# A change to a kernel

A Trainium2 kernel in raw Bass. Each change is traced through the code before it is run; then its result is given, and at the end why.

## The inputs

From the reference program:

~~~python
D_MODEL = 1024
BATCH = 1
SEQ = 1024
DEPTH = 1
CTX_LEN = 256
GRID_W = 64
N_MOD = 6
EPS = 1e-6
GLA_HEADS = 4
GLA_DK = 64
GLA_DV = 128
GLA_LR = 16
GLA_TAU = 16.0
GLA_CHUNK = 64
ML_HEADS = 4
ML_DH = 128
ML_CHUNK = 64
CONV_K = 3
N_GROUPS = 4
EXP_PER_GROUP = 8
N_EXPERTS = N_GROUPS * EXP_PER_GROUP
TOP_K = 2
D_EXPERT = 512
MOE_BLOCK = 128
GLA_QK_W = GLA_HEADS * GLA_DK
GLA_V_W = GLA_HEADS * GLA_DV
ML_W = ML_HEADS * ML_DH
MIX_W = GLA_V_W + ML_W
IN_SPLITS = (GLA_QK_W, GLA_QK_W, GLA_V_W, GLA_V_W, 2 * GLA_LR, 2 * ML_W, ML_W, ML_W, 2 * ML_HEADS, 2 * ML_HEADS)
IN_W = sum(IN_SPLITS)
MIX_WIDTH = 512
N_BRANCH = 4
MLA_HEADS = 8
QK_NOPE = 64
QK_ROPE = 32
V_HEAD = 64
Q_LORA = 384
KV_LORA = 256
ROPE_THETA = 10000.0
Q_BLOCK = 128
POOL_WINDOWS = (2, 4, 8, 16)
POOL_GROUP = MIX_WIDTH // 4
SSD_HEADS = 8
SSD_HEADDIM = 64
SSD_GROUPS = 2
SSD_STATE = 64
SSD_CHUNK = 128
CONV_WIDTH = 4
SSD_XBC = SSD_HEADS * SSD_HEADDIM + 2 * SSD_GROUPS * SSD_STATE
LRU_BLOCKS = 8
def setup_inputs(seed=0):
    out = dict(first_inputs(seed))
    for name, value in second_inputs(seed + 1).items():
        if name != "x":
            out[name + "_2"] = value
    return out
def setup_inputs(seed=0):
    import zlib
    import numpy as np
    out = dict(_drawn_inputs(seed))
    spreads = {}
    factors = {'ml_conv_b': 8.0,
     'ml_i_b': 8.0,
     'ml_norm_g': 3.014,
     'router_group_b': 3.49,
     'router_expert_b': 4.253,
     'q_norm_2': 8.0,
     'kv_norm_2': 8.0,
     'ssd_conv_b_2': 48.168,
     'ssd_d_2': 39.336,
     'lru_conv_b_2': 12.986,
     'lru_b_a_2': 200.0,
     'lru_b_i_2': 64.0,
     'g_ple_2': 200.0,
     'pool_scale_2': 5.961,
     'ssd_dt_bias_2': 64.0,
     'ssd_a_log_2': 8.0,
     'ssd_norm_2': 8.0,
     'lru_w_a_2': 2.925,
     'g_mlp_2': 3.628}
    for name, (base, spread) in spreads.items():
        noise = np.random.default_rng([zlib.crc32(name.encode()), seed]).standard_normal(out[name].shape)
        drawn = base * np.exp(spread * noise) if base else spread * noise
        out[name] = __import__('jax').numpy.asarray(drawn.astype(out[name].dtype))
    for name, factor in factors.items():
        out[name] = (out[name] * factor).astype(out[name].dtype)
    return out
~~~

## The kernel

This version passes the check below. Parts that the changes do not touch are left out, as marked.

~~~python
import math
from contextlib import ExitStack
import numpy as np
import concourse.bass as bass
from concourse import mybir
F32 = mybir.dt.float32
I32 = mybir.dt.int32
F32R = mybir.dt.float32r
U32 = mybir.dt.uint32
ALU = mybir.AluOpType
ACT = mybir.ActivationFunctionType
AX = mybir.AxisListType
P = 128
D = 1024
KD = D // P
SEQ, CTX = 1024, 256
TOT = CTX + SEQ
EPS = 1e-6
CH = 128
NCC, NCX = CTX // CH, SEQ // CH
NCH = NCC + NCX
GRID_W = 64
NEG = -1e30
BANK = 512
NE, NG, EG, DE = 32, 4, 8, 512
# ... lines 26 to 38 left out
    def sb(self, name, shape, dt=F32):
        return self.stack.enter_context(self.nc.sbuf_tensor(f"{self.name}_{name}", shape, dt, align_bytes=ALIGN if dt == F32R else 32))
    def ps(self, name, shape=(P, BANK)):
        return self.stack.enter_context(self.nc.psum_tensor(f"{self.name}_{name}", list(shape), F32))
    def sem(self, name):
        self.used.append(self.nc.alloc_semaphore(f"{self.name}_{name}"))
        return self.used[-1]
    def sems(self, name, n):
        return [self.sem(f"{name}{i}") for i in range(n)]
class Steps:
    def __init__(self, eng, sem, n=0):
        self.eng, self.sem, self.n = eng, sem, n
    def then(self, ins):
        ins.then_inc(self.sem, 1)
        self.n = self.n + 1
        self.eng.wait_ge(self.sem, self.n)
# ... lines 55 to 96 left out
ML_H, ML_D = 4, 128
ORDER = [list(range(NCH)), list(range(NCC - 1, -1, -1)) + list(range(NCH - 1, NCC - 1, -1))]
# ... lines 99 to 102 left out
class Head:
    NT, SLABS, RING = 2 * KD, 4, 3
    PIECES = [(0, BANK), (BANK, BANK), (2 * BANK, CTX)]
    def __init__(self, nc, s, q, A, C, hh, hl, banks):
        self.nc, self.A, self.C, self.h, self.mod = nc, A, C, (hh, hl), C["mod"]
        self.cs, self.bias = s.sb("cs", [P, KD, 2]), s.sb("bias", [P, 6 * KD])
        self.x = q.sb("x", [P, KD, TOT])
        self.w, self.rows = [q.sb(f"w{j}", [P, 4 * BANK]) for j in range(self.RING)], q.sb("rows", [2, self.NT * P])
# ... lines 111 to 113 left out
        self.pm, self.ps, self.slab = banks[0], banks[1:4], banks[4:8]
# ... lines 115 to 118 left out
        self.moved, self.turned = s.sem("h_moved"), s.sem("h_turned")
# ... lines 120 to 134 left out
        S = self.nc.scalar
# ... lines 136 to 157 left out
        mm_ = self.nc.tensor.matmul
# ... lines 159 to 171 left out
            mm = self.nc.tensor.transpose(self.pm[:, 2 * n:2 * n + 2], self.rows[:, n * P:(n + 1) * P], self.C["ident"][0:2, 0:2])
        mm.then_inc(self.turned, 1)
    def vector(self, dve):
        V, st = self.nc.vector, Steps(dve, self.own)
# ... lines 176 to 229 left out
class Inputs:
    def __init__(self, nc, s, A, R, hh, hl, banks):
        self.nc, self.A, self.R, self.h, self.banks = nc, A, R, (hh, hl), banks
# ... lines 233 to 237 left out
        self.filled, self.begun, self.taken, self.rounded, self.turned, self.placed = (
            s.sem("z_" + n) for n in ("filled", "begun", "taken", "rounded", "turned", "placed"))
        self.w_in, self.split, self.used, self.stored = s.sems("w_in", 2), s.sems("split", 2), s.sems("used", 2), s.sems("z_stored", 3)
        self.made = self.moved = 0
        self.first = len(self.pieces) - sum(map(sum, MEMORY_FILLS))
        self.bank = [i % 3 if i < self.first else i % 2 for i in range(len(self.pieces))]
        self.modulated, self.reduced, self.biased = s.sem("z_modulated"), s.sem("z_reduced"), s.sem("z_biased")
        self.quarters = self.sums = 0
        self.rows = [i for i, p in enumerate(self.pieces) if Z_V <= p[0] < Z_MQK or Z_MV <= p[0] < Z_G]
# ... lines 247 to 270 left out
    def multiply(self, pe, count=1):
        for i in range(self.made, min(self.made + count, len(self.pieces))):
            n, a, m, last = self.pieces[i]
            j = n % 2
            pe.wait_ge(self.split[j], n // 2 + 1)
            earlier = [x for x in range(i) if self.bank[x] == self.bank[i]]
            if earlier:
                pe.wait_ge(self.taken, earlier[-1] + 1)
            if n == 0:
                self.head.ready(pe, i)
            out = self.banks[self.bank[i]][:, 0:m]
            for k in range(KD):
                part = slice(k * P, (k + 1) * P)
                mm = product3(self.nc, out, (self.high[j][:, part], self.low[j][:, part]), (self.h[0][:, k, a:a + m], self.h[1][:, k, a:a + m]), k == 0, k == KD - 1)
            mm.then_inc(self.used[j] if last else self.begun, 1)
            self.made += 1
    def rest(self, i):
        return self.A["ada_w"][Head.SLABS + i // 4][:, i % 4 * D:(i % 4 + 1) * D]
    def modulate(self, dve, count):
        for i in range(self.quarters, min(self.quarters + count, N_REST)):
            n, s = N_Z + i, i // 4
            dve.wait_ge(self.w_in[n % 2], 16 * (n // 2 + 1))
            if i % 4 == 0 and s >= 2:
                dve.wait_ge(self.reduced, s - 1)
            for x in range(2):
                k, w, acc = i % 4 * 2 + x, self.raw[n % 2][:, x * BANK:(x + 1) * BANK], self.acc[s % 2][:]
                dve.wait_ge(self.modulated, 2 * i + x)
                if k == 0:
                    self.nc.vector.tensor_scalar(acc, w, self.head.cs[:, k, 0:1], None, ALU.mult).then_inc(self.modulated, 1)
                else:
                    self.nc.vector.scalar_tensor_tensor(acc, w, self.head.cs[:, k, 0:1], acc, ALU.mult, ALU.add).then_inc(self.modulated, 1)
            self.quarters += 1
# ... lines 303 to 309 left out
    def bias(self, dve, out):
# ... lines 311 to 313 left out
    def arrived(self, eng, i):
        n, a, m, last = self.pieces[i]
# ... lines 316 to 319 left out
    def take(self, act, count, to=None):
        S = self.nc.scalar
        for i in range(self.moved, min(self.moved + count, len(self.pieces))):
            n, a, m, last = self.pieces[i]
            src = self.banks[self.bank[i]][:, 0:m]
            self.arrived(act, i)
            if i in self.slot:
                use = [x for x in self.slot if self.slot[x] == self.slot[i] and x < i]
                if use and max(use) in self.rows:
                    act.wait_ge(self.turned, self.rows.index(max(use)) + 1)
                if use and max(use) in self.out:
                    act.wait_ge(self.stored[self.slot[i]], 16 * sum(x in self.out for x in use))
                S.activation(self.ob[self.slot[i]][:, 0:m], src, ACT.Copy).then_inc(self.taken, 1)
            else:
                dst = to(n, a, m)
                for x, (d, lo, hi) in enumerate(dst):
                    ins = S.activation(d, src[:, lo:hi] if len(d.shape) == 2 else src[:, lo:hi].rearrange("p (r c) -> p r c", c=GRID_W), ACT.Copy)
                ins.then_inc(self.taken, 1)
            self.moved += 1
    def store(self, sp, n):
        for i, (tile, a, m, last) in enumerate(self.pieces):
            if tile == n:
                sp.wait_ge(self.taken, i + 1)
                sp.dma_start(self.R["z_g"][self.gate_of(n)][:, a - CTX:a - CTX + m], self.ob[self.slot[i]][:, 0:m]).then_inc(self.stored[self.slot[i]], 16)
    def turn(self, pe, bank, ident):
        x = self.turns
        i = self.rows[x]
        n, a, m, last = self.pieces[i]
# ... lines 348 to 354 left out
    def place(self, act, bank, v):
        x = self.places
        n, a, m, last = self.pieces[self.rows[x]]
        head = n - Z_V if n < Z_MQK else n - Z_MV
        act.wait_ge(self.turned, x + 1)
        self.nc.scalar.activation(v[:, a // P:(a + m) // P, head, 0:P], bank[:, 0:m].rearrange("p (c t) -> p c t", t=P), ACT.Copy).then_inc(self.placed, 1)
        self.places += 1
class Embedding:
    UNITS = 2 * KD
    def __init__(self, nc, s, A, R, Z, hs, mem):
        self.nc, self.A, self.R, self.Z, self.mem, self.raw = nc, A, R, Z, mem, mem.emb_raw
        self.high, self.low = ([hs[:, x, k, 0:D] for k in range(4)] for x in range(2))
        self.arrived, self.rounded, self.split, self.made, self.taken = (s.sem("e_" + n) for n in ("arrived", "rounded", "split", "made", "taken"))
        self.stored = s.sems("e_stored", 3)
        self.multiplied = self.moved = 0
# ... lines 370 to 376 stand in the diff
                pool.wait_ge(self.split, i)
            pool.dma_start(raw if i < 2 else raw.rearrange("p (n c) -> p n c", n=4), part).then_inc(self.arrived, 16)
            if i == 0:
                self.Z.arrived(pool, len(self.Z.pieces) - 1)
            pool.wait_ge(self.arrived, 16 * (i + 1))
# ... lines 382 to 384 left out
    def multiply(self, pe, count):
        for m in range(self.multiplied, min(self.multiplied + count, self.UNITS)):
            n, c = divmod(m, 2)
            if m == 0:
                pe.wait_ge(self.split, 4)
                pe.wait_ge(self.Z.taken, len(self.Z.pieces))
            if m >= 2:
                pe.wait_ge(self.taken, m - 1)
            cut = slice(c * BANK, (c + 1) * BANK)
            for k in range(2):
                w = slice((n % 4 * 2 + k) * P, (n % 4 * 2 + k + 1) * P)
                x = 2 + n // 4
                mm = product3(self.nc, self.Z.banks[m % 2][:], (self.high[x][:, w], self.low[x][:, w]), (self.high[k][:, cut], self.low[k][:, cut]), k == 0, k == 1)
            mm.then_inc(self.made, 1)
            self.multiplied += 1
    def take(self, act, count):
        for m in range(self.moved, min(self.moved + count, self.UNITS)):
            n, c = divmod(m, 2)
            j = m % 3
            if m < 3:
                act.wait_ge(self.Z.stored[j], 16 * sum(self.Z.slot[i] == j for i in self.Z.out))
            else:
                act.wait_ge(self.stored[j], 16 * (m // 3))
            act.wait_ge(self.made, m + 1)
            self.nc.scalar.activation(self.Z.ob[j][:], self.Z.banks[m % 2][:], ACT.Copy).then_inc(self.taken, 1)
            act.wait_ge(self.taken, m + 1)
            act.dma_start(self.R["pw"][n][:, c * BANK:(c + 1) * BANK], self.Z.ob[j][:]).then_inc(self.stored[j], 16)
            self.moved += 1
# ... lines 413 to 415 left out
class GridConv:
    TILES, QUERIES, ROWS = 8, 4, SEQ // GRID_W
    def __init__(self, nc, s, q, A, R, w, b):
        self.nc, self.A, self.R, self.w, self.b = nc, A, R, w, b
# ... lines 420 to 422 left out
        self.consts, self.zeroed, self.summed, self.own, self.gated, self.stored = (
            s.sem("c_" + n) for n in ("consts", "zeroed", "summed", "own", "gated", "stored"))
        self.steps = 0
# ... lines 426 to 441 left out
        V, j, rows = self.nc.vector, n % 2, self.ROWS
        st = Steps(dve, self.own, self.steps)
# ... lines 444 to 458 left out
        self.steps = st.n
    def gate(self, act, n):
        act.wait_ge(self.summed, n + 1)
        cut = slice(0 if n >= self.QUERIES else CTX, TOT)
# ... lines 463 to 465 left out
class Linear:
# ... lines 467 to 471 left out
        self.nc, self.A, self.R, self.Z, self.pa, self.pk, self.pst, self.C = nc, A, R, Z, pa, pk, pst, C
# ... lines 473 to 479 left out
            self.state, self.mid, self.o = t.sb("state", [P, 4, GLA_DV]), t.sb("mid", [P, 4, GLA_DV]), t.sb("o", [P, 2, GLA_H, GLA_DV])
# ... lines 481 to 504 left out
        V, st = self.nc.vector, Steps(dve, self.own)
# ... lines 506 to 545 left out
        S, u = self.nc.scalar, self.u
# ... lines 547 to 551 left out
        S, g, u, f = self.nc.scalar, self.g, self.u, self.f
# ... lines 553 to 569 left out
    def span(self, n, d):
        return slice(ORDER[d][n] * CH, (ORDER[d][n] + 1) * CH)
    def step_tensor(self, pe, n, fills):
        mm_, pa, pk, pst = self.nc.tensor.matmul, self.pa, self.pk, self.pst
# ... lines 574 to 576 left out
        if i >= 0:
            if i:
                pe.wait_ge(self.o_taken, 2 * i)
            for d in range(2):
                for h in range(GLA_H):
                    r, at = slice(64 * (h % 2), 64 * (h % 2) + 64), (2 * d + h // 2) * CH
# ... lines 583 to 586 left out
            mm = self.nc.tensor.transpose(pk[:, q * CH:(q + 1) * CH], self.qk[q // 2][:, 2 + q % 2, self.span(n, q // 2)], self.C["ident"][:])
        mm.then_inc(self.kt_done, 1)
        self.Z.multiply(pe, fills[0])
        if i >= 0:
            pe.wait_ge(self.masked, i * 2 + 2)
            pe.wait_ge(self.mid_done, i + 1)
            for d in range(2):
                for h in range(GLA_H):
                    r, at = slice(64 * (h % 2), 64 * (h % 2) + 64), (2 * d + h // 2) * CH
# ... lines 596 to 605 left out
    def step_vector(self, dve, n, between):
        V = self.nc.vector
        st = Steps(dve, self.own, self.done + 3 * n)
# ... lines 609 to 627 left out
        V.tensor_tensor(self.state[:], self.state[:], self.mid[:], ALU.add).then_inc(self.stated, 1)
        dve.wait_ge(self.stated, n + 2)
    def kt_scalar(self, act, n):
        act.wait_ge(self.kt_done, n + 1)
        act.wait_ge(self.stepped, n)
        self.nc.scalar.activation(self.kt[:], self.pk[:].rearrange("p (q t) -> p q t", t=CH), ACT.Copy).then_inc(self.kt_taken, 1)
    def o_scalar(self, act, n):
# ... lines 635 to 637 left out
        act.wait_ge(self.o_done, i + 1)
        if i:
            act.wait_ge(self.o_stored, 32 * i)
        for x in range(2):
            self.nc.scalar.activation(self.o[:, :, x::2, :], self.pa[:, x].rearrange("p (d h e) -> p d h e", d=2, h=2), ACT.Copy).then_inc(self.o_taken, 1)
        act.wait_ge(self.o_taken, 2 * i + 2)
        for d in range(2):
            at = self.chunk(n, d) - NCC
            act.dma_start(self.R["og"][d, at * CH:(at + 1) * CH, :], self.o[:, d].rearrange("p h e -> p (h e)")).then_inc(self.o_stored, 16)
    def over(self, eng):
        eng.wait_ge(self.o_stored, 32 * NCX)
        eng.wait_ge(self.conv.stored, 16 * self.conv.TILES)
        eng.wait_ge(self.stated, NCH + 1)
class Memory:
    W = ML_D + 1
    def __init__(self, nc, s, q, A, R, Z, banks, C, earlier):
# ... lines 654 to 677 stand in the diff
        sp.wait_ge(self.zeroed, 2)
        for d in range(2):
            r = slice(32 * d, 32 * d + 4)
            sp.dma_start(self.ig[r, :], self.R["z_small"][4 * d:4 * d + 4, :]).then_inc(self.got, 16)
            sp.dma_start(self.fg[r, :], self.R["z_small"][32 + 4 * d:36 + 4 * d, :]).then_inc(self.got, 16)
        sp.dma_start(self.ib[:], self.A["ml_i_b"]).then_inc(self.got, 16)
        sp.dma_start(self.fb[:], self.A["ml_f_b"]).then_inc(self.got, 16)
    def gates_vector(self, dve):
        V, st = self.nc.vector, Steps(dve, self.own)
        ig, fg, t, unit = self.ig, self.fg, self.t, self.unit
        self.earlier.over(dve)
        V.memset(self.v[:, :, :, ML_D:], 1.0).then_inc(self.fourth, 1)
        V.memset(ig[:], 0.0).then_inc(self.zeroed, 1)
        V.memset(fg[:], 0.0).then_inc(self.zeroed, 1)
        st.then(V.memset(unit[:], 1.0))
        dve.wait_ge(self.got, 96)
        st.then(V.tensor_scalar(fg[:], fg[:], self.fb[:], None, ALU.add))
        st.then(V.scalar_tensor_tensor(t[:], fg[:], -1.0, fg[:], ALU.mult, ALU.min))
        dve.wait_ge(self.exped, 2)
        st.then(V.scalar_tensor_tensor(fg[:], fg[:], 0.0, t[:], ALU.min, ALU.subtract))
        seg = [[(slice(0, 4), slice(0, TOT), None)],
               [(slice(32, 36), slice(CTX - 1, None, -1), None), (slice(32, 36), slice(TOT - 1, CTX - 1, -1), 0)]]
        st.then(V.memset(t[:], 0.0))
        for d in range(2):
            for r, c, first in seg[d]:
                st.then(V.tensor_tensor_scan(out=t[r, c], data0=unit[r, c], data1=fg[r, c],
                                             initial=0.0 if first is None else t[r, 0:1], op0=ALU.mult, op1=ALU.add))
        st.then(V.tensor_scalar(ig[:], ig[:], self.ib[:], None, ALU.add))
        st.then(V.tensor_tensor(ig[:], ig[:], t[:], ALU.subtract))
        st.then(V.memset(fg[:], 0.0))
        for d in range(2):
            for r, c, first in seg[d]:
                st.then(V.tensor_tensor_scan(out=fg[r, c], data0=ig[r, c], data1=ig[r, c],
# ... lines 711 to 721 stand in the diff
        S.activation(self.t[:], self.t[:], ACT.Exp).then_inc(self.exped, 1)
# ... lines 723 to 733 stand in the diff
            n = min(8, 2 * NCH - 8 * b)
            for j in range(n):
# ... lines 736 to 765 stand in the diff
            if n in REDUCED:
# ... lines 767 to 779 stand in the diff
                    pe.wait_ge(self.q_in[d], i + 1)
# ... lines 781 to 812 stand in the diff
            act.dma_start(self.R["om"][d, self.late(n, d), :], self.o[:, d].rearrange("p h e -> p (h e)")).then_inc(self.stored[d], 16)
    def vector(self, dve):
        V, H, W = self.nc.vector, ML_H, self.W
        heads = lambda x: x.rearrange("p (h t) -> p h t", h=H)
        three = lambda x: x[:, 0:3 * W].rearrange("p (h t) -> p h t", t=W)
# ... lines 818 to 862 stand in the diff
                dve.wait_ge(self.den_read, 3 * i + 3)
                st.then(V.scalar_tensor_tensor(self.den[:], self.den[:], -1.0, self.den[:], ALU.mult, ALU.max))
                for d in range(2):
                    st.then(V.tensor_tensor(self.den[:, d], self.den[:, d], self.cols[:, NCH + ORDER[d][n], d], ALU.max))
                st.then(V.reciprocal(self.den[:], self.den[:]))
                for d in range(2):
                    if i:
# ... lines 870 to 891 stand in the diff
        pa, pk, pst = s.ps("pa", [P, 2, BANK]), s.ps("pk"), s.ps("pst", [P, 2, BANK])
        blank = s.sb("blank", [P, P])
        Z = Inputs(nc, s, A, R, hs[:, 0], hs[:, 1], [s.ps(f"z{j}") for j in range(3)])
        constants = Linear.constants(s)
        with Stage(nc, "hd") as q:
# ... lines 897 to 899 left out
        with Stage(nc, "ml") as q:
            mem = Memory(nc, s, q, A, R, Z, [pa[:, 0], pa[:, 1], pst[:, 0], pst[:, 1], pk[:], Z.banks[2][:]], C, lin)
        mem.emb = emb = Embedding(nc, s, A, R, Z, hs, mem)
        turned = [pst[:, 0], pst[:, 1]]
        lin_v = lin.v[:].rearrange("p c (h e) -> p c h e", h=GLA_H)
        with nc.Block() as block:
            @block.sync
            def _(sp):
# ... lines 908 to 912 left out
                for n in range(N_Z):
# ... lines 914 to 916 left out
                    if n == 2:
                        sp.wait_ge(C["blanked"], 1)
                        sp.dma_start(R["yrows"][NE * SLOT:NBLK * SLOT, :].rearrange("(p b) (x n) -> p (b x) n", p=P, n=P),
                                     blank[:].unsqueeze(1).broadcast_to([P, KD * (NBLK - NE), P])).then_inc(C["cleared"], 16)
                        sp.dma_start(R["slots"].rearrange("(p b c) n -> p b (c n)", p=P, b=10),
                                     blank[:, 0:80].bitcast(I32).unsqueeze(1).broadcast_to([P, 10, 80])).then_inc(C["cleared"], 16)
# ... lines 923 to 1026 left out
class Bridge:
    H, NO, NW, NB, NT, NU = 8, 3, 3, 2, 3, 2 * KD
    def __init__(self, nc, A, R, C):
        self.nc, self.A, self.R, self.C, self.mod = nc, A, R, C, C["mod"]
# ... lines 1031 to 1039 left out
        self.rows_in = [m.sb(f"rows_in{j}", [P, D]) for j in range(2)]
# ... lines 1041 to 1045 left out
        self.hot, self.both, self.cum = s.sb("hot", [P, NCX, 2, NE]), s.sb("both", [P, NCX, NE]), s.sb("cum", [P, NCX, NE])
# ... lines 1047 to 1081 left out
        A, R = self.A, self.R
# ... lines 1083 to 1183 left out
        T, C, mod = self.nc.tensor, self.C, self.mod
# ... lines 1185 to 1295 left out
        S = self.nc.scalar
# ... lines 1297 to 1423 left out
        V, mod, H = self.nc.vector, self.mod, self.H
        st = Steps(dve, self.own)
        heads = lambda x: x.rearrange("p (h e) -> p h e", h=H)
# ... lines 1427 to 1675 left out
        px, py, pg, pu, pt = s.ps("px", [P, 2 * BANK]), s.ps("py", [P, 2 * BANK]), s.ps("pg"), s.ps("pu"), s.ps("pt")
        carry = s.sb("carry", [P, 1])
        idx_in, scattered, stored = s.sem("idx_in"), s.sem("scattered"), s.sems("stored", 2)
        (carried, rounded, left, used, turned, xh_done, xl_done, silu, hid_done, h_turned, hh_done, hl_done, taken) = (s.sem(n) for n in (
            "carried", "rounded", "left", "used", "turned", "xh_done", "xl_done", "silu", "hid_done", "h_turned", "hh_done", "hl_done", "taken"))
# ... lines 1681 to 1732 left out
                        mm = nc.tensor.transpose(px[:, k * P:(k + 1) * P], x[j][:, k * P:(k + 1) * P], C["ident"][:])
# ... lines 1734 to 1744 left out
                        mm = nc.tensor.transpose(pt[:, k * P:(k + 1) * P], hid[:, k * P:(k + 1) * P], C["ident"][:])
# ... lines 1746 to 1888 left out
SH, SHD, SDN = 8, 64, 64
# ... lines 1890 to 1896 left out
        self.nc, self.A, self.R, self.C, self.h, self.gains = nc, A, R, C, (high, rest), gains
# ... lines 1898 to 1906 left out
        self.got, self.x_in = s.sems("j_got", self.NR), s.sems("j_x_in", 4)
# ... lines 1908 to 1917 left out
        cut = slice(q * 2 * P, (q + 1) * 2 * P)
# ... lines 1919 to 1924 left out
    def store(self, sp):
        for k in range(KD):
            sp.wait_ge(self.ended, k + 1)
            sp.dma_start(self.R["xa"][k], self.x[:, k, :]).then_inc(self.stored, 16)
        self.over(sp)
# ... lines 1930 to 1954 left out
        V, st = self.nc.vector, Steps(dve, self.own)
        at = lambda t: slice(t * P, (t + 1) * P)
# ... lines 1957 to 2026 left out
        S = self.nc.scalar
# ... lines 2028 to 2062 left out
        T, C = self.nc.tensor, self.C
# ... lines 2064 to 2110 left out
        self.nc, self.R, self.h, self.total, self.banks = nc, R, h, 2 * N_UG, banks
        self.W = Weights(nc, s, A["w_ug"], D, N_UG)
        self.ob = [s.sb(f"ob{j}", [P, SEQ]) for j in range(2)]
        self.begun, self.taken, self.stored = s.sem("begun"), s.sem("u_taken"), s.sems("u_stored", 2)
# ... lines 2115 to 2123 left out
        W, g, j = self.W, self.nc.gpsimd, n % 2
# ... lines 2125 to 2148 left out
    def multiply(self, pe, count=1):
        for m in range(self.made, min(self.made + count, self.total)):
            if m >= self.AHEAD:
                self.unit(pe, m)
            self.made += 1
# ... lines 2154 to 2159 left out
    def take(self, act, count=1):
        for m in range(self.moved, min(self.moved + count, self.total)):
            n, c = divmod(m, 2)
            if c:
                act.wait_ge(self.W.used[n % 2], n // 2 + 1)
            else:
                act.wait_ge(self.begun, n + 1)
                if n >= 2:
                    act.wait_ge(self.stored[n % 2], n // 2 * 16)
            self.nc.scalar.activation(self.ob[n % 2][:, c * BANK:(c + 1) * BANK], self.banks[m % len(self.banks)][:], ACT.Copy).then_inc(self.taken, 1)
            self.moved += 1
    def store(self, sp, n):
        sp.wait_ge(self.taken, 2 * n + 2)
        dst = self.R["u"][n] if n < N_U else self.R["gates"][n - N_U]
        sp.dma_start(dst, self.ob[n % 2][:]).then_inc(self.stored[n % 2], 16)
# ... lines 2175 to 2180 left out
        self.got, self.angled, self.own, self.done = s.sem("r_got"), s.sem("r_angled"), s.sem("r_own"), s.sem("r_done")
# ... lines 2182 to 2188 left out
        V, st, cosf, sinf = self.nc.vector, Steps(dve, self.own), self.cos, self.sin
# ... lines 2190 to 2213 left out
        self.nc, self.A, self.R, self.F, self.ps = nc, A, R, F, banks
# ... lines 2215 to 2220 left out
        (self.got, self.convd, self.summed, self.gated, self.ready, self.own, self.stored, self.done, self.act_own, self.gelued) = (
            s.sem("l_" + n) for n in ("got", "convd", "summed", "gated", "ready", "own", "stored", "done", "act_own", "gelued"))
# ... lines 2223 to 2308 left out
    def store(self, act, n):
        act.wait_ge(self.done, n + 1)
        act.dma_start(self.R["y"][12 + n], self.g[n][:]).then_inc(self.stored, 16)
# ... lines 2312 to 2601 left out
class Attention:
    QB = SEQ // P
    SCALE = (NOPE + ROPE) ** -0.5
# ... lines 2605 to 2771 left out
        def take(parts):
            nonlocal begun
            begun += parts
            F.take(act, made + begun // 2 - F.moved)
# ... lines 2776 to 3041 left out
class Tail:
    NB, NW, NHID, NPW = 6, 3, KD + 1, 8
# ... lines 3044 to 3163 left out
    def scalar(self, act):
# ... lines 3165 to 3173 left out
        for u, (kind, c, q, n) in enumerate(self.units):
            b, cut = self.banks[self.place[u] % self.NB], slice(c * BANK, (c + 1) * BANK)
# ... lines 3176 to 3206 left out
    def vector(self, dve):
# ... lines 3208 to 3222 left out
        def scale(j, k):
            at = self.x[:, k, j % 2 * BANK:(j % 2 + 1) * BANK]
# ... lines 3225 to 3236 left out
        def remainder(j, k):
            cut = slice(j % 2 * BANK, (j % 2 + 1) * BANK)
            dve.wait_ge(self.h_high, j * KD + k + 1)
            V.tensor_tensor(self.h[1][:, k, cut], self.y[k % 2][:], self.h[0][:, k, cut].bitcast(F32), ALU.subtract).then_inc(self.h_low, 1)
        for u, (kind, c, q, n) in enumerate(self.units):
            b, at, i = self.banks[self.place[u] % self.NB], self.x[:, n, c * BANK:(c + 1) * BANK], self.rank[u]
# ... lines 3243 to 3254 left out
            if kind == self.EMB:
# ... lines 3256 to 3260 left out
                V.tensor_tensor(at, at, self.sg[i % 2][:], ALU.add).then_inc(self.added, 1)
# ... lines 3262 to 3276 left out
def tail(nc, A, R, C, out, high, rest, gains):
    with Stage(nc, "t") as s:
        T = Tail(nc, s, A, R, C, out, high, rest, gains)
        with nc.Block() as block:
# ... lines 3281 to 3287 left out
            def _(pe):
                T.tensor(pe)
            @block.scalar
            def _(act):
                T.scalar(act)
# ... lines 3293 to 3299 stand in the diff
    R = {k: nc.dram_tensor(k, shape, F32, kind="Internal").ap() for k, shape in SCRATCH.items()}
    R["slots"] = nc.dram_tensor("slots", ((NBLK + 2) * SLOT, 16), I32, kind="Internal").ap()
    with Stage(nc, "all") as s:
        C = {k: s.sb(k, shape, dt) for k, shape, dt in (
            ("keep", [P, 2, P], I32), ("cut", [P, 2, P], F32), ("cutq", [P, P], F32), ("ident", [P, P], F32),
            ("earlier", [P, P], F32))}
        load(nc, "consts", [(t[:], A[k]) for k, t in C.items()])
        C["ones"], C["mod"], C["dest"], C["wt"] = s.sb("ones", [P, P]), s.sb("mod", [P, 6 * KD, 2]), s.sb("dest", [P, NCX, 2], I32), s.sb("wt", [P, NCX, 2])
        filled = s.sem("filled")
# ... lines 3309 to 3323 left out
def lay_out(I):
# ... lines 3325 to 3332 left out
    q, k, v, g, lr, mqk, mv, mo, mi, mf = np.split(w, np.cumsum([256, 256, 512, 512, 32, 1024, 512, 512, 8]), axis=1)
# ... lines 3334 to 3366 left out
def lay_out_second(I, A):
# ... lines 3368 to 3370 left out
    last = np.zeros((D, P), w.dtype)
# ... lines 3372 to 3425 left out
~~~

## The check

Each version is built for the chip and then run in the instruction-level simulator with its race detector on. The run must end, and the outputs must be finite and agree with the reference within bounds. A version can fail by a data race, a semaphore race, a deadlock, NaN or inf, wrong values, a read of memory that it has not written, or a refusal by the build. The simulator fills memory that was never written with NaN and refuses most reads of bytes that still belong to an earlier tile.

## Change 1, to the kernel above

~~~diff
--- before.py
+++ after.py
@@ -370,7 +370,7 @@
     def gpsimd(self, pool):
         A, g = self.A, self.nc.gpsimd
         parts = [A["pT"][:, 0, :], A["pT"][:, 1, :], *(A["w_ple"][4 * x:4 * x + 4, :, D:D + 2 * P].rearrange("n p c -> p n c") for x in range(2))]
-        pool.wait_ge(self.mem.start, 2)
+        pool.wait_ge(self.mem.start, 1)
         for i, part in enumerate(parts):
             raw = self.raw[:]
             if i:
@@ -654,24 +654,26 @@
         self.nc, self.A, self.R, self.Z, self.C, self.earlier = nc, A, R, Z, C, earlier
         self.X, self.Q, self.EQ, self.EX = banks[0:4:2], banks[1:4:2], banks[4], banks[5]
         self.banks = [banks[0], banks[1], banks[4]]
-        self.negm, self.cols = q.sb("negm", [64, TOT]), q.sb("cols", [P, 2 * NCH, 2, ML_H])
+        self.cols, self.mend, self.mbefore = q.sb("cols", [P, 2 * NCH, 2, ML_H]), q.sb("mend", [P, NCH, 2, ML_H]), q.sb("mbefore", [P, NCH, 2, ML_H])
+        self.kd = q.sb("kd", [P, 2, NCH, 2, ML_H])
         self.ib, self.fb = q.sb("ib", [64, 1]), q.sb("fb", [64, 1])
         self.v = q.sb("v", [P, NCH, ML_H, self.W])
         with Stage(nc, q.name + "a") as t:
-            self.ig, self.fg, self.t, self.unit = (t.sb(n, [64, TOT]) for n in ("ig", "fg", "t", "unit"))
+            self.ig, self.fg, self.t, self.unit, self.negm = (t.sb(n, [64, TOT]) for n in ("ig", "fg", "t", "unit", "negm"))
         with Stage(nc, q.name + "b") as t:
             self.q, self.k = t.sb("q", [P, ML_H, SEQ]), t.sb("k", [P, ML_H, TOT])
-            self.arg, self.inter, self.kw = ([t.sb(f"{n}{d}", [P, ML_H, CH]) for d in range(2)] for n in ("arg", "inter", "kw"))
+            self.arg, self.kw = ([t.sb(f"{n}{d}", [P, ML_H, CH]) for d in range(2)] for n in ("arg", "kw"))
+            self.inter = [[t.sb(f"inter{d}{x}", [P, ML_H, CH]) for x in range(2)] for d in range(2)]
             self.state, self.o = t.sb("state", [P, 2, ML_H, self.W]), t.sb("o", [P, 2, ML_H, CH])
-            self.den, self.kd = t.sb("den", [P, 2, ML_H]), t.sb("kd", [P, 2, 2, ML_H])
+            self.den = t.sb("den", [P, 2, ML_H])
             Z.acc = [t.sb(f"acc{j}", [P, BANK]) for j in range(2)]
             self.emb_raw = t.sb("emb_raw", [P, D])
-            self.mbefore = t.sb("mbefore", [P, 2, ML_H])
-        (self.zeroed, self.got, self.exped, self.rows, self.turned, self.own, self.read, self.in_, self.start, self.o_done, self.den_read, self.stepped, self.updated) = (
-            s.sem("m_" + n) for n in ("zeroed", "got", "exped", "rows", "turned", "own", "read", "in", "start", "o_done", "den_read", "stepped", "updated"))
-        self.decayed, self.fourth, self.given = s.sem("m_decayed"), s.sem("m_fourth"), s.sem("m_given")
-        self.rows_up, self.args, self.exps, self.qk_done, self.kt_done, self.q_in, self.weighed, self.kw_done, self.gave, self.arg_own, self.stored = (
-            s.sems("m_" + n, 2) for n in ("rows_up", "args", "exps", "qk_done", "kt_done", "q_in", "weighed", "kw_done", "gave", "arg_own", "stored"))
+        (self.zeroed, self.got, self.exped, self.rows, self.turned, self.own, self.read, self.k_in, self.queries_in, self.start, self.o_done, self.den_read, self.stepped, self.updated) = (
+            s.sem("m_" + n) for n in ("zeroed", "got", "exped", "rows", "turned", "own", "read", "k_in", "queries_in", "start", "o_done", "den_read", "stepped", "updated"))
+        self.decayed, self.fourth, self.given, self.sent, self.rates = (s.sem("m_" + n) for n in ("decayed", "fourth", "given", "sent", "rates"))
+        self.masked, self.inter_exped, self.arg_exped, self.qk_done, self.kt_done, self.q_in, self.weighed, self.kw_done, self.stored = (
+            s.sems("m_" + n, 2) for n in ("masked", "inter_exped", "arg_exped", "qk_done", "kt_done", "q_in", "weighed", "kw_done", "stored"))
+        self.rows_in = [s.sems(f"m_rows_in{d}", 2) for d in range(2)]
     def gates_load(self, sp):
         self.earlier.over(sp)
         sp.wait_ge(self.earlier.spilled, 16)
@@ -711,11 +713,22 @@
                                              initial=0.0 if first is None else fg[r, 0:1], op0=ALU.max, op1=ALU.max))
         st.then(V.tensor_scalar(self.negm[:], fg[:], -1.0, None, ALU.mult))
         V.tensor_tensor(t[:], self.negm[:], t[:], ALU.subtract).then_inc(self.rows, 1)
-        self.steps = st.n
         for b in range(3):
             dve.wait_ge(self.turned, b + 1)
             n = min(8, 2 * NCH - 8 * b)
             V.tensor_copy(self.cols[:, 8 * b:8 * b + n], self.banks[b][:, 0:n * 64].rearrange("p (c d r) -> p c d r", d=2, r=32)[:, :, :, 0:ML_H]).then_inc(self.read, 1)
+        mend, before, kd = self.mend, self.mbefore, self.kd
+        dve.wait_ge(self.turned, 4)
+        V.tensor_copy(mend[:], self.EQ[:, 256:256 + 2 * ML_H * NCH].rearrange("p (d h c) -> p c d h", d=2, h=ML_H)).then_inc(self.read, 1)
+        dve.wait_ge(self.read, 4)
+        st.then(V.memset(before[:], 0.0))
+        st.then(V.tensor_scalar(before[:, 1:, 0], mend[:, 0:NCH - 1, 0], -1.0, None, ALU.mult))
+        st.then(V.tensor_scalar(before[:, 0:NCC - 1, 1], mend[:, 1:NCC, 1], -1.0, None, ALU.mult))
+        st.then(V.tensor_scalar(before[:, NCC:NCH - 1, 1], mend[:, NCC + 1:, 1], -1.0, None, ALU.mult))
+        st.then(V.tensor_scalar(before[:, NCH - 1, 1], mend[:, 0, 1], -1.0, None, ALU.mult))
+        st.then(V.tensor_tensor(kd[:, 0], self.cols[:, 0:NCH], mend[:], ALU.add))
+        V.tensor_tensor(kd[:, 1], before[:], mend[:], ALU.add).then_inc(self.rates, 1)
+        self.steps = st.n
     def gates_scalar(self, act):
         S = self.nc.scalar
         act.wait_ge(self.own, 3)
@@ -723,11 +736,24 @@
         act.wait_ge(self.exped, 1)
         S.activation(self.t[:], self.t[:], ACT.Ln, bias=1.0).then_inc(self.exped, 1)
     def loads(self, act):
+        S = self.nc.scalar
+        act.wait_ge(self.rows, 1)
+        for d in range(2):
+            act.dma_start(self.R["negm"][d, 0], self.negm[32 * d:32 * d + ML_H, :]).then_inc(self.sent, 16)
         act.wait_ge(self.read, 3)
-        S = self.nc.scalar
         S.activation(self.cols[:, NCH:], self.cols[:, NCH:], ACT.Exp).then_inc(self.exped, 1)
-        act.dma_start(self.q[:], self.R["mqk"][0:4, :, CTX:TOT].rearrange("n p t -> p n t")).then_inc(self.in_, 16)
-        act.dma_start(self.k[:], self.R["mqk"][4:8].rearrange("n p t -> p n t")).then_inc(self.in_, 16)
+        act.wait_ge(self.rates, 1)
+        S.activation(self.kd[:], self.kd[:], ACT.Exp).then_inc(self.exped, 1)
+        act.wait_ge(self.exped, 4)
+        S.activation(self.kd[:, 0], self.kd[:, 0], ACT.Copy, scale=ML_D ** -0.5).then_inc(self.exped, 1)
+        act.wait_ge(self.sent, 32)
+        act.dma_start(self.k[:], self.R["mqk"][4:8].rearrange("n p t -> p n t")).then_inc(self.k_in, 16)
+        act.dma_start(self.q[:], self.R["mqk"][0:4, :, CTX:TOT].rearrange("n p t -> p n t")).then_inc(self.queries_in, 16)
+        for i in range(2):
+            self.load_rows(act, i)
+    def load_rows(self, act, i):
+        for d in range(2):
+            act.dma_start(self.inter[d][i % 2][:], self.R["negm"][d][:, :, self.span(NCC + i, d)].broadcast_to([P, ML_H, CH])).then_inc(self.rows_in[d][i % 2], 16)
     def gates_tensor(self, pe):
         pe.wait_ge(self.rows, 1)
         for b in range(3):
@@ -736,30 +762,41 @@
                 a, c = (8 * b + j) // NCH, (8 * b + j) % NCH
                 mm = self.nc.tensor.transpose(self.banks[b][:, j * 64:(j + 1) * 64], (self.ig, self.t)[a][:, c * CH:(c + 1) * CH], self.C["ident"][0:64, 0:64])
             mm.then_inc(self.turned, 1)
+        for d in range(2):
+            for h in range(ML_H):
+                at = 256 + (d * ML_H + h) * NCH
+                mm = self.nc.tensor.matmul(self.EQ[:, at:at + NCH], self.C["ident"][0:64, 32 * d + h:32 * d + h + 1].broadcast_to([64, P]),
+                                           self.negm[:, (CH - 1 if d == 0 else 0)::CH], start=True, stop=True)
+        mm.then_inc(self.turned, 1)
     def span(self, n, d):
         return slice(ORDER[d][n] * CH, (ORDER[d][n] + 1) * CH)
     def late(self, n, d):
         return slice((ORDER[d][n] - NCC) * CH, (ORDER[d][n] - NCC + 1) * CH)
     def four(self, bank, four, d):
         return [bank[:, h * self.W:(h + 1) * self.W] for h in range(3)] + [four[:, d * self.W:(d + 1) * self.W]]
+    def keys_tensor(self, pe, n):
+        for d in range(2):
+            if n:
+                pe.wait_ge(self.updated, 3 * (n - 1) + d + 1)
+            for h in range(ML_H):
+                mm = self.nc.tensor.transpose(self.X[d][:, h * CH:(h + 1) * CH], self.k[:, h, self.span(n, d)], self.C["ident"][:])
+            mm.then_inc(self.kt_done[d], 1)
     def tensor(self, pe, fills):
         mm_, Z, H = self.nc.tensor.matmul, self.Z, ML_H
-        pe.wait_ge(self.in_, 32)
-        pe.wait_ge(self.read, 3)
-        pe.wait_ge(self.start, 2)
+        pe.wait_ge(self.k_in, 16)
+        pe.wait_ge(self.read, 4)
+        pe.wait_ge(self.start, 1)
         pe.wait_ge(self.fourth, 1)
         pe.wait_ge(Z.taken, Z.first)
+        self.keys_tensor(pe, 0)
         for n in range(NCH):
             i = n - NCC
-            for d in range(2):
-                if n:
-                    pe.wait_ge(self.updated, 3 * (n - 1) + d + 1)
-                for h in range(H):
-                    mm = mm_(self.X[d][:, h * CH:(h + 1) * CH], self.C["ident"][0:64, 32 * d + h:32 * d + h + 1].broadcast_to([64, P]), self.negm[:, self.span(n, d)], start=True, stop=True)
-                mm.then_inc(self.rows_up[d], 1)
-                if i >= 0:
-                    if i:
-                        pe.wait_ge(self.given, 3 * i)
+            if i >= 0:
+                if i == 0:
+                    pe.wait_ge(self.queries_in, 16)
+                else:
+                    pe.wait_ge(self.given, 3 * i)
+                for d in range(2):
                     for h in range(H):
                         mm = mm_(self.Q[d][:, h * CH:(h + 1) * CH], self.k[:, h, self.span(n, d)], self.q[:, h, self.late(n, d)], start=True, stop=True)
                     mm.then_inc(self.qk_done[d], 1)
@@ -767,13 +804,6 @@
                 Z.reduce(pe, self.EQ, REDUCED[n])
             Z.multiply(pe, fills[n][0])
             self.emb.multiply(pe, EMBED_FILLS[n][0])
-            for d in range(2):
-                pe.wait_ge(self.args[d], n + 1)
-                for h in range(H):
-                    mm = self.nc.tensor.transpose(self.X[d][:, h * CH:(h + 1) * CH], self.k[:, h, self.span(n, d)], self.C["ident"][:])
-                mm.then_inc(self.kt_done[d], 1)
-            Z.multiply(pe, fills[n][1])
-            self.emb.multiply(pe, EMBED_FILLS[n][1])
             pe.wait_ge(self.updated, 3 * n)
             if i >= 0:
                 for d in range(2):
@@ -781,32 +811,54 @@
                     pe.wait_ge(self.weighed[d], i + 1)
                     for h, out in enumerate(self.four(self.Q[d], self.EQ, d)):
                         mm_(out, self.arg[d][:, h, :], self.v[:, ORDER[d][n], h, :], start=True, stop=False)
-                        mm = mm_(out, self.inter[d][:, h, :], self.state[:, d, h, :], start=False, stop=True)
+                        mm = mm_(out, self.inter[d][i % 2][:, h, :], self.state[:, d, h, :], start=False, stop=True)
                     mm.then_inc(self.o_done, 1)
             for d in range(2):
                 pe.wait_ge(self.kw_done[d], n + 1)
                 for h, out in enumerate(self.four(self.X[d], self.EX, d)):
                     mm = mm_(out, self.kw[d][:, h, :], self.v[:, ORDER[d][n], h, :], start=True, stop=True)
                 mm.then_inc(self.stepped, 1)
-            Z.multiply(pe, fills[n][2])
-            self.emb.multiply(pe, EMBED_FILLS[n][2])
+            Z.multiply(pe, fills[n][1])
+            self.emb.multiply(pe, EMBED_FILLS[n][1])
+            if n + 1 < NCH:
+                self.keys_tensor(pe, n + 1)
+    def keys_scalar(self, act, n):
+        for d in range(2):
+            act.wait_ge(self.kt_done[d], n + 1)
+            if n:
+                act.wait_ge(self.stepped, 2 * (n - 1) + d + 1)
+            for h in range(ML_H):
+                ins = self.nc.scalar.activation(self.kw[d][:, h, :], self.X[d][:, h * CH:(h + 1) * CH], ACT.Copy, scale=self.kd[:, 0, ORDER[d][n], d, h:h + 1])
+            ins.then_inc(self.kw_done[d], 1)
+    def decays_scalar(self, act, n):
+        S, i = self.nc.scalar, n - NCC
+        for d in range(2):
+            c, inter = ORDER[d][n], self.inter[d][i % 2]
+            act.wait_ge(self.masked[d], i + 1)
+            for h in range(ML_H):
+                ins = S.activation(inter[:, h, :], inter[:, h, :], ACT.Exp, bias=self.mbefore[:, c, d, h:h + 1])
+            ins.then_inc(self.inter_exped[d], 1)
+            for h in range(ML_H):
+                ins = S.activation(self.arg[d][:, h, :], self.arg[d][:, h, :], ACT.Exp, bias=self.cols[:, c, d, h:h + 1])
+            ins.then_inc(self.arg_exped[d], 1)
     def scalar(self, act, fills):
-        S, Z = self.nc.scalar, self.Z
+        Z = self.Z
+        self.keys_scalar(act, 0)
         for n in range(NCH):
             i = n - NCC
-            for d in range(2):
-                act.wait_ge(self.args[d], n + 1)
-                if i >= 0:
-                    S.activation(self.inter[d][:], self.inter[d][:], ACT.Exp).then_inc(self.exps[d], 1)
-                    S.activation(self.arg[d][:], self.arg[d][:], ACT.Exp).then_inc(self.exps[d], 1)
-                S.activation(self.kd[:, d], self.kd[:, d], ACT.Exp).then_inc(self.exps[d], 1)
-            Z.take(act, fills[n][0] + fills[n][1])
-            self.emb.take(act, EMBED_FILLS[n][0] + EMBED_FILLS[n][1])
-            if i > 0:
-                self.store(act, n - 1)
-            Z.take(act, fills[n][2])
-            self.emb.take(act, EMBED_FILLS[n][2])
-        self.store(act, NCH - 1)
+            Z.take(act, fills[n][0])
+            self.emb.take(act, EMBED_FILLS[n][0])
+            if NCC <= n + 1 < NCH:
+                self.decays_scalar(act, n + 1)
+            if i >= 0:
+                self.store(act, n)
+            if 0 <= i < NCX - 2:
+                act.wait_ge(self.o_done, 2 * i + 2)
+                self.load_rows(act, i + 2)
+            Z.take(act, fills[n][1])
+            self.emb.take(act, EMBED_FILLS[n][1])
+            if n + 1 < NCH:
+                self.keys_scalar(act, n + 1)
     def store(self, act, n):
         for d in range(2):
             act.wait_ge(self.given, 3 * (n - NCC + 1))
@@ -818,45 +870,34 @@
         both = lambda x: x[:, 0:2 * W].rearrange("p (d t) -> p d t", t=W)
         wide = lambda x, w=CH: x.unsqueeze(2).broadcast_to([P, x.shape[1], w])
         scale = ML_D ** -0.5
-        dve.wait_ge(self.exped, 3)
-        for x in (self.state, self.mbefore):
-            V.memset(x[:], 0.0).then_inc(self.start, 1)
-        dve.wait_ge(self.start, 2)
+        dve.wait_ge(self.sent, 32)
+        V.memset(self.state[:], 0.0).then_inc(self.start, 1)
+        dve.wait_ge(self.start, 1)
         st = Steps(dve, self.own, self.steps)
-        dve.wait_ge(self.in_, 32)
+        dve.wait_ge(self.exped, 5)
+        def mask(n):
+            i = n - NCC
+            for d in range(2):
+                dve.wait_ge(self.rows_in[d][i % 2], 16 * (i // 2 + 1))
+                V.tensor_tensor(self.arg[d][:], self.inter[d][i % 2][:], self.C["cut"][:, d].unsqueeze(1).broadcast_to([P, H, CH]), ALU.add).then_inc(self.masked[d], 1)
+        def weigh_queries(n):
+            i = n - NCC
+            if i == 0:
+                dve.wait_ge(self.queries_in, 16)
+            for d in range(2):
+                dve.wait_ge(self.inter_exped[d], i + 1)
+                inter = self.inter[d][i % 2]
+                V.tensor_tensor(inter[:], inter[:], self.q[:, :, self.late(n, d)], ALU.mult).then_inc(self.q_in[d], 1)
         for n in range(NCH):
             i = n - NCC
-            for d in range(2):
-                last = CH - 1 if d == 0 else 0
-                bcol = self.cols[:, ORDER[d][n], d]
-                dve.wait_ge(self.rows_up[d], n + 1)
-                pm = heads(self.X[d][:])
-                mend = pm[:, :, last]
-                st.then(V.tensor_tensor(self.kd[:, d, 0], bcol, mend, ALU.add))
-                st.then(V.tensor_tensor(self.kd[:, d, 1], self.mbefore[:, d], mend, ALU.add))
-                if i >= 0:
-                    st.then(V.tensor_tensor(self.inter[d][:], pm, wide(self.mbefore[:, d]), ALU.add))
-                    st.then(V.tensor_tensor(self.arg[d][:], pm, wide(bcol), ALU.add))
-                    st.then(V.tensor_tensor(self.arg[d][:], self.arg[d][:], self.C["cut"][:, d].unsqueeze(1).broadcast_to([P, H, CH]), ALU.min))
-                V.tensor_scalar(self.mbefore[:, d], mend, -1.0, None, ALU.mult).then_inc(self.args[d], 1)
-            self.Z.modulate(dve, MODULATION_FILLS[n][0])
-            for d in range(2):
-                e = n if i < 0 else i * 3 + NCC
-                if i >= 0:
-                    dve.wait_ge(self.exps[d], e + 1)
-                    V.tensor_tensor(self.inter[d][:], self.inter[d][:], self.q[:, :, self.late(n, d)], ALU.mult).then_inc(self.q_in[d], 1)
-                    dve.wait_ge(self.exps[d], e + 2)
+            if i >= 0:
+                for d in range(2):
+                    dve.wait_ge(self.arg_exped[d], i + 1)
                     dve.wait_ge(self.qk_done[d], i + 1)
                     V.scalar_tensor_tensor(self.arg[d][:], heads(self.Q[d][:]), scale, self.arg[d][:], ALU.mult, ALU.mult).then_inc(self.weighed[d], 1)
-                dve.wait_ge(self.exps[d], e + (1 if i < 0 else 3))
-                dve.wait_ge(self.kt_done[d], n + 1)
-                V.scalar_tensor_tensor(self.kw[d][:], heads(self.X[d][:]), scale, wide(self.kd[:, d, 0]), ALU.mult, ALU.mult).then_inc(self.kw_done[d], 1)
-            self.Z.modulate(dve, MODULATION_FILLS[n][1])
+            self.Z.modulate(dve, MODULATION_FILLS[n][0])
             if i >= 0:
                 dve.wait_ge(self.o_done, 2 * i + 2)
-            for d in range(2):
-                V.tensor_tensor(self.state[:, d], self.state[:, d], wide(self.kd[:, d, 1], W), ALU.mult).then_inc(self.decayed, 1)
-            if i >= 0:
                 for d in range(2):
                     V.tensor_copy(self.den[:, d, 0:3], three(self.Q[d])[:, :, ML_D]).then_inc(self.den_read, 1)
                 V.tensor_copy(self.den[:, :, 3], both(self.EQ)[:, :, ML_D]).then_inc(self.den_read, 1)
@@ -870,22 +911,28 @@
                         dve.wait_ge(self.stored[d], 16 * i)
                     V.tensor_tensor(self.o[:, d, 0:3], three(self.Q[d])[:, :, 0:ML_D], wide(self.den[:, d, 0:3]), ALU.mult).then_inc(self.given, 1)
                 V.tensor_tensor(self.o[:, :, 3], both(self.EQ)[:, :, 0:ML_D], wide(self.den[:, :, 3]), ALU.mult).then_inc(self.given, 1)
-            self.Z.modulate(dve, MODULATION_FILLS[n][2])
+            if NCC <= n + 1 < NCH:
+                mask(n + 1)
+            self.Z.modulate(dve, MODULATION_FILLS[n][1])
+            for d in range(2):
+                V.tensor_tensor(self.state[:, d], self.state[:, d], wide(self.kd[:, 1, ORDER[d][n], d], W), ALU.mult).then_inc(self.decayed, 1)
             dve.wait_ge(self.decayed, 2 * n + 2)
             for d in range(2):
                 dve.wait_ge(self.stepped, 2 * n + d + 1)
                 V.tensor_tensor(self.state[:, d, 0:3], self.state[:, d, 0:3], three(self.X[d]), ALU.add).then_inc(self.updated, 1)
             V.tensor_tensor(self.state[:, :, 3], self.state[:, :, 3], both(self.EX), ALU.add).then_inc(self.updated, 1)
             dve.wait_ge(self.updated, 3 * n + 3)
-            self.Z.modulate(dve, MODULATION_FILLS[n][3])
+            if NCC <= n + 1 < NCH:
+                weigh_queries(n + 1)
+            self.Z.modulate(dve, MODULATION_FILLS[n][2])
     def over(self, eng):
         for d in range(2):
             eng.wait_ge(self.stored[d], 16 * NCX)
 LINEAR_FILLS = [(1, 1)] * 4 + [(2, 1)] * 4 + [(1, 1)] * 2
-MEMORY_FILLS = [(1, 0, 1)] * 6 + [(0, 0, 0)] * 4
-REDUCED = {6: 1, 7: 2, 8: 2, 9: 1}
-EMBED_FILLS = [(0, 0, 0)] * 7 + [(2, 2, 2)] * 2 + [(2, 2, 0)]
-MODULATION_FILLS = [(0, 0, 0, 0)] * 5 + [(1, 2, 1, 2)] * 2 + [(2, 2, 2, 2)] + [(1, 2, 1, 2)] * 2
+MEMORY_FILLS = [(1, 1)] * 6 + [(0, 0)] * 4
+REDUCED = {6: 1, 7: 1, 8: 1, 9: 2}
+EMBED_FILLS = [(0, 0)] * 7 + [(3, 3)] * 2 + [(2, 2)]
+MODULATION_FILLS = [(0, 0, 0)] * 4 + [(0, 0, 1)] + [(1, 1, 2)] + [(2, 1, 2)] * 4
 def first_scans(nc, A, R, mod, C):
     with Stage(nc, "zs") as s:
         hs = s.sb("hs", [P, 2, KD, TOT], F32R)
@@ -3293,7 +3340,7 @@
             @block.vector
             def _(dve):
                 T.vector(dve)
-SCRATCH = dict(z_small=(64, TOT), z_g=(KD, P, SEQ), mqk=(8, P, TOT), og=(2, SEQ, 512), om=(2, SEQ, 512),
+SCRATCH = dict(z_small=(64, TOT), z_g=(KD, P, SEQ), mqk=(8, P, TOT), og=(2, SEQ, 512), om=(2, SEQ, 512), negm=(2, 1, ML_H, TOT),
                x1=(KD, P, SEQ), h2rows=(SEQ, D), yrows=(NBLK * SLOT, D),
                u=(N_U, P, SEQ), gates=(4 * KD, P, SEQ), y=(16, P, SEQ), xa=(KD, P, SEQ), xb=(KD, P, SEQ), pw=(KD, P, SEQ))
 def program(nc, A, out):
~~~

### Trace

1. The diff in order.
 - `Embedding.gpsimd` waits for `start` 1 instead of 2.
 - `Memory.__init__`: `negm` moves into stage "a". `mend`, `mbefore`, `kd` become per-chunk tiles in `q`. `inter` is doubled. The semaphores are renamed.
 - `gates_vector` adds a fourth read, from `EQ[:, 256:336]`, and builds `before` and `kd`.
 - `loads` sends `negm` to DRAM, exponentiates `kd`, then loads `k`, `q` and the rows.
 - `gates_tensor` adds eight matmuls into `EQ[:, 256:336]`.
 - `keys_tensor`, `keys_scalar`, `decays_scalar`, `mask` and `weigh_queries` replace the row broadcast on PE.
 - The fill tables and SCRATCH `negm` change.

2. `start`: one `memset(self.state[:])` now increments it. The gpsimd and PE waits are both 1, so the counts agree.

3. Space. `q` loses 5120 bytes of `negm` and gains 320 + 320 + 640. Stage "b" gains 4096 for two more `inter` tiles and loses 96. The net is about +160 bytes per partition; the total cannot be formed from the printed lines.

4. Overlay. If "b" is laid over "a", "a" holds five tiles of 5120 bytes: ig 0, fg 5120, t 10240, unit 15360, negm 20480 to 25600. "b" has q at 0 to 16384 and k at 16384 to 36864, so k covers negm. Can k land while negm is still read? The DMA reads close with `act.wait_ge(self.sent, 32)`. The PE reads close through turned 4, then DVE's read 4, then `rates`, which ACT awaits. `arg`, `inter` and `state` start at or above 36864, beyond "a". The overlay holds.

5. The chunk constants. ORDER[1] is [1, 0, 9, 8, ..., 2]. `before[0:1, 1] = -mend[1]` serves chunk 0. `before[2:9, 1] = -mend[3:10]` serves chunks 2 to 8. `before[9, 1] = -mend[0]` serves chunk 9. Chunk 1 keeps 0. Direction 0 shifts by one, with chunk 0 at 0. This matches the old running `mbefore`. `kd[:, 0]` reads `cols[0:NCH]`, while ACT exponentiates only `cols[NCH:]`, so they are disjoint.

6. The new matmuls: `EQ[:, at:at + NCH]`, at = 256 + (4d + h)·10, so columns 256 to 335 of the pk bank. The moving operand `negm[:, 127::128]` has 10 columns on 64 partitions, and every partition was written by the full `tensor_scalar` from `fg`. The rearrange `(d h c)` matches `at`. The values are sound.

7. Who else uses that bank then? `self.banks = [banks[0], banks[1], banks[4]]` and `self.EQ = banks[4]`, so `banks[2]` in the transposes is the same pk bank.
 - PE, b = 2: n = min(8, 20 − 16) = 4 transposes into columns 0 to 255, then `mm.then_inc(self.turned, 1)` brings turned to 3.
 - PE next, with no wait between: the `for d`/`for h` matmuls into columns 256 to 335 of the same bank. Only the last increments, turned to 4.
 - DVE, b = 2: `dve.wait_ge(self.turned, b + 1)` passes at 3, and `V.tensor_copy(self.cols[:, 16:20], self.banks[2][:, 0:256]...)` reads the pk bank.

8. Does any line order the copy against the matmuls? PE's only wait in `gates_tensor` is `rows` 1, passed before all the transposes. The wait for `read` stands in `tensor`, after `gates_tensor`. DVE waits for turned 4 only after issuing the b = 2 copy. Hence DVE may read pk on all 128 partitions while PE writes pk on all 128. The columns are disjoint, but the Trainium skill's PSUM page says a TensorE write and a VectorE read of one bank and quadrant collide even at disjoint columns, with an error and wrong data for the reader.

9. Is the overlap likely as well as possible? DVE waits for each `turned` and has only small copies (64 elements per partition for b = 0 and 1, 32 for b = 2). It is released by turned 3 exactly as PE starts eight matmuls. The two streams start together unless DVE is far behind. In the version before, PE had no work in this bank between turned 3 and `pe.wait_ge(self.read, 3)`, so that version had no such window.

10. The scan loop, X banks. `keys_tensor(n + 1)` waits for updated 3n + d + 1, so DVE has read `X[d]`. ACT reads `X[d]` after `kt_done`. PE rewrites it after `kw_done[d]` n + 1. DVE reads after `stepped` 2n + d + 1. Each use is ordered.

11. The `inter` buffers. `load_rows(0)` and `(1)` bring each `rows_in` to 16. `mask(2)` and `mask(3)` wait for 16, and `mask(4)` (i = 2) waits for 32, filled by `load_rows(2)`, which follows o_done 2 at i = 0. The last load is i + 2 = 7, and `mask(9)` waits for 16·4 = 64. DVE's multiply waits for `inter_exped`, and PE waits for `q_in` i + 1. `arg` is rewritten by `mask(n + 1)` only after `dve.wait_ge(self.o_done, 2 * i + 2)`. No race stands here.

12. Deadlock at n = 2. ACT runs `decays_scalar(3)`, awaiting `masked` 2. DVE gives that after o_done 2 and its outputs. PE needs arg_exped 1, q_in 1 and kw_done 3, all made at n = 1. ACT's `store(2)` needs given 3, made before `mask(3)`. The order has no cycle.

13. `cut` is now added instead of taken with min. With 0 and −1e30 in it both give the same result here, since `negm` is minus the running maximum, so the kept sums are at most 0; the lines that fill it are left out. `EMBED_FILLS` sums to 6 + 6 + 4 = 16 = UNITS, and `MEMORY_FILLS` to 12 as before. `MODULATION_FILLS` falls from 32 to 25 and `REDUCED` from 6 to 5. At n = 9 five slabs need 20 quarters, and 20 are done by the end of n = 8. Whatever finishes the remainder is left out.

14. Weighing. The scan loop's new accesses close, and the left-out lines for `cut` and the modulation remainder support no fault. What stays open is the pk bank in `gates_tensor`: the PE writes behind turned 3 and the DVE copy released by turned 3 are ordered by nothing, and they run nearly together. It comes before the scan loop, so it should be met first. The forecast is a PSUM bank conflict reported as a data race; the remaining chance is that the detector compares only bytes.

Verdict before the run: it fails with a data race (chance of passing: 21 in 100).

### Result

The version failed with a data race.

~~~text
PsumBankConflict: PSUM bank conflict (core 0): DVE READ(zs_pk) and the earlier PE WRITE(zs_pk) both use PSUM bank 2, partitions 0-31, and nothing orders them: the earlier instruction is PE instruction #1819 and engine DVE is only synchronized with PE instructions through #1811.
Prior Instruction I-2552 :  PE Matmult out=[dt.float32@zs_pk_set+326:[[512, 128], [1, 10]]] in=[dt.float32@mla_negm_set:[[1280, 64], [128, 10]], dt.float32@all_ident_set+35:[[128, 64], [0, 128]]] start_tensor_calc=True stop_tensor_calc=True tile_size=(64, 128) tile_position=(0, 0)  update:S[zs_m_turned]++1
Current Instruction I-5156 : DVE TensorCopy wait:S[zs_m_turned]>=3 out=[dt.float32@ml_cols_set+128:[[160, 128], [1, 32]]] in=[dt.float32@zs_pk_set:[[512, 128], [32, 8], [1, 4]]]  update:S[zs_m_read]++1
~~~

## Trying a fix

Step 8 found it: PE #1819 is the last negm matmul, DVE's read the b = 2 copy released by turned 3. PE must await read 3. Separately, as a precaution, a wait for exped 5, ACT's own scaled write of `kd[:, 0]`, is added in `loads`.

~~~diff
--- before.py
+++ after.py
@@ -747,4 +747,5 @@
         act.wait_ge(self.exped, 4)
         S.activation(self.kd[:, 0], self.kd[:, 0], ACT.Copy, scale=ML_D ** -0.5).then_inc(self.exped, 1)
+        act.wait_ge(self.exped, 5)
         act.wait_ge(self.sent, 32)
         act.dma_start(self.k[:], self.R["mqk"][4:8].rearrange("n p t -> p n t")).then_inc(self.k_in, 16)
@@ -763,4 +764,5 @@
                 mm = self.nc.tensor.transpose(self.banks[b][:, j * 64:(j + 1) * 64], (self.ig, self.t)[a][:, c * CH:(c + 1) * CH], self.C["ident"][0:64, 0:64])
             mm.then_inc(self.turned, 1)
+        pe.wait_ge(self.read, 3)
         for d in range(2):
             for h in range(ML_H):
~~~

Read 3 needs only turned 3, so PE's wait makes no cycle, and turned 4 and read 4 follow it. The exped 5 wait sits behind its own producer on ACT, so it always completes. No space or count changes. The remaining risk is a fault the first message hid, in left-out lines around the modulation remainder, the loads or the values; it seems modest. Chance of passing: 80 in 100.

The patched version deadlocked.

~~~text
DeadlockException: Deadlock detected!
simulate(): machine quiescent with 38 timeline(s) still parked — deadlock:
  The program has branches, so an instruction said to be still to come may never run.
  Core 0: PE is stuck at I-3560 (Matmult, kernel.py:307): zs_z_modulated (Sem118) is 50 and must be >= 56. Everything found on this core that adds to it has ru
~~~

### A second try, on top of the first

The bank conflict is gone; a fault it hid now shows. `modulate` adds two per quarter, so modulated 50 is 25 quarters, the sum of the new `MODULATION_FILLS`: 1 + 4 + 4·5. The former table gave 32. A slab is four quarters, so PE's wait for 56 is slab seven. The new `REDUCED` gives five, so this wait likely stands in a left-out reduction after the scan. The message, cut at "has ru", indicates that nothing more adds. DVE must supply 32 again, and `REDUCED` six as before, since a left-out count likely does the last two. With cumulative quarters 1, 5, 11, 18, 25, 32 for n = 4 to 9, the reductions 1, 2, 2, 1 find theirs by the first fill, and quarters 8 to 28 find their `reduced` counts.

~~~diff
--- before.py
+++ after.py
@@ -933,7 +933,7 @@
 LINEAR_FILLS = [(1, 1)] * 4 + [(2, 1)] * 4 + [(1, 1)] * 2
 MEMORY_FILLS = [(1, 1)] * 6 + [(0, 0)] * 4
-REDUCED = {6: 1, 7: 1, 8: 1, 9: 2}
+REDUCED = {6: 1, 7: 2, 8: 2, 9: 1}
 EMBED_FILLS = [(0, 0)] * 7 + [(3, 3)] * 2 + [(2, 2)]
-MODULATION_FILLS = [(0, 0, 0)] * 4 + [(0, 0, 1)] + [(1, 1, 2)] + [(2, 1, 2)] * 4
+MODULATION_FILLS = [(0, 0, 0)] * 4 + [(0, 0, 1)] + [(1, 1, 2)] + [(2, 2, 2)] + [(2, 2, 3)] * 3
 def first_scans(nc, A, R, mod, C):
     with Stage(nc, "zs") as s:
~~~

At n = 7 slab three needs quarter 11, the first of DVE's first fill; at n = 8 slab five needs quarter 19, the last of that fill. Quarter 28 needs reduced 6, given at n = 9 before its `o_done`. So no cycle forms, and both totals match the version before. The risk is in the left-out reduction, the weight loads, or wrong values that the deadlock hid. Chance of passing: 79 in 100.

The patched version passed the check.

The pass shows that waiting for read 3 cures the bank conflict and that 32 quarters with six reductions in the scan end the run; the patched version was not run on a chip. The wait orders the `negm` matmuls after all three of DVE's copies, of which only the third reads pk. The `REDUCED` hunk, resting on guessed left-out lines, and the `exped` 5 wait, resting on printed code, were not tested alone; no message named `kd`. The changed fill tables are partly taken back.

## Why change 1 failed

For the first fault the rule that decides is bank and partitions, not bytes: the Trainium skill's PSUM page has a TensorE write and a VectorE read of one bank and quadrant collide. Before the change, `pe.wait_ge(self.read, 3)` in `tensor` came before PE's next use of pk in the printed lines. A run on a chip could go wrong too, where the two accesses overlap in time (not run): the page measures a collision error and wrong read data even at disjoint columns.

For the second the rule is a sum: a wait for at least a count passes only if the increments that the program issues reach that count. `MODULATION_FILLS` sets how many such increments DVE issues, so its total has to meet the highest count that PE awaits. No fill that a reduction awaits may itself wait for what PE does after that reduction. Before the change the totals were 32 and 6.

The trace in hindsight. The forecast was right, by the true cause of the first failure: steps 7 and 8 decided it, and the result settles the doubt in step 14, since the bytes did not overlap and the checker still reported the bank.

Step 13 counted the shortfall, 25 against 32 and 5 against 6, but left it to lines not shown. Step 14's "support no fault" for the modulation remainder was wrong: with the conflict cured, the run deadlocked at 50 of 56. The two totals were changed together, so no run shows what either does alone.

Step 9's account of the version before rests in part on call lines left out.

To carry over. When matmuls are added into free columns of a PSUM bank that another engine is about to evacuate, check which semaphore value releases that read and whether the new writes are ordered against it; disjoint columns in one bank and quadrant do not separate them. When a fill table's total falls, find the printed line that makes up the difference before calling it harmless.
